# A change to a kernel

A Trainium2 kernel in Tile for eight cores. Each change is traced through the code before it is run; then its result is given, and at the end why.

## The inputs

From the reference program:

~~~python
D_MODEL = 1024
BATCH = 1
SEQ = 1024
DEPTH = 1
N_ATTN_HEADS = 8
HEAD_DIM = 64
ATTN_WIDTH = N_ATTN_HEADS * HEAD_DIM
N_CONV_GROUPS = 8
CONV_GROUP_DIM = 64
CONV_WIDTH = N_CONV_GROUPS * CONV_GROUP_DIM
CONV_KSIZE = 3
D_FF = 2816
Q_BLOCK = 128
N_SUBLAYERS = 3
N_MOD = 3
EPS = 1e-6
FFN_RES_WEIGHT = 0.5
MIX_IN_WIDTH = 3 * CONV_WIDTH + 3 * ATTN_WIDTH + 2 * D_MODEL
kernel_name = "hybrid_shortconv_stickbreaking_macaron_block"
_drawn_inputs = setup_float32
def setup_float32(seed: int = 0) -> dict:
    key = jax.random.key(0)
    ks = jax.random.split(key, 24)
    f32 = jnp.float32
    L, D = DEPTH, D_MODEL
    def nrm(k, shape, s):
        return jax.random.normal(k, shape, f32) * s
    return {
        "x": nrm(ks[0], (BATCH, SEQ, D), 1.0),
        "c": nrm(ks[1], (BATCH, D), 1.0),
        "w_ada": nrm(ks[2], (L, D, N_SUBLAYERS * N_MOD * D), 0.5 * D ** -0.5),
        "b_ada": nrm(ks[3], (L, N_SUBLAYERS * N_MOD * D), 0.02),
        "norm1_g": 1.0 + nrm(ks[4], (L, D), 0.02),
        "ffn1_w_gu": nrm(ks[5], (L, D, 2 * D_FF), D ** -0.5),
        "ffn1_w_down": nrm(ks[6], (L, D_FF, D), D_FF ** -0.5),
        "norm2_g": 1.0 + nrm(ks[7], (L, D), 0.02),
        "w_mix_in": nrm(ks[8], (L, D, MIX_IN_WIDTH), D ** -0.5),
        "b_merge": nrm(ks[9], (L, 2, D), 0.02),
        "conv_w": nrm(ks[10], (L, CONV_KSIZE, CONV_WIDTH), CONV_KSIZE ** -0.5),
        "w_conv_out": nrm(ks[11], (L, CONV_WIDTH, D), CONV_WIDTH ** -0.5),
        "w_attn_out": nrm(ks[12], (L, ATTN_WIDTH, D), ATTN_WIDTH ** -0.5),
        "w_out": nrm(ks[13], (L, D, D), D ** -0.5),
        "norm3_g": 1.0 + nrm(ks[14], (L, D), 0.02),
        "ffn2_w_gu": nrm(ks[15], (L, D, 2 * D_FF), D ** -0.5),
        "ffn2_w_down": nrm(ks[16], (L, D_FF, D), D_FF ** -0.5),
        "final_g": 1.0 + nrm(ks[17], (D,), 0.02),
    }
def setup_float32(seed=0):
    import zlib
    import numpy as np
    out = dict(_drawn_inputs(seed))
    spreads = {}
    factors = {'norm1_g': 8.0,
     'norm2_g': 7.217,
     'b_merge': 8.0,
     'norm3_g': 64.0,
     'final_g': 8.093,
     'w_attn_out': 3.04}
    for name, (base, spread) in spreads.items():
        noise = np.random.default_rng([zlib.crc32(name.encode()), seed]).standard_normal(out[name].shape)
        drawn = base * np.exp(spread * noise) if base else spread * noise
        out[name] = __import__('jax').numpy.asarray(drawn.astype(out[name].dtype))
    for name, factor in factors.items():
        out[name] = (out[name] * factor).astype(out[name].dtype)
    return out
def setup_inputs():
    return {k: jnp.asarray(v).astype(jnp.bfloat16) for k, v in setup_float32(0).items()}
~~~

## The kernel

This version passes the check below. Parts that the changes do not touch are left out, as marked.

~~~python
import concourse.bass as bass
import concourse.tile as tile
from concourse import mybir
BF = mybir.dt.bfloat16
F32 = mybir.dt.float32
ALU = mybir.AluOpType
AF = mybir.ActivationFunctionType
AX = mybir.AxisListType
GROUPS = [list(range(8))]
ALL = ("core_a", "core_b", "hbm")
P = 128
H = 64
EPS = 1e-6
HS = 2816 // 8
HT = ((0, 128), (128, 128), (256, 96))
NEG = -1.0e30
def input_shard_spec():
    return {
        "x": (None, ALL, None),
        "c": (None, ALL),
        "w_ada": (None, ALL, None),
        "ffn1_w_down": (None, ALL, None),
        "ffn2_w_down": (None, ALL, None),
    }
def kernel(tc, ins, outs):
    nc = tc.nc
# ... lines 27 to 40 stand in the diff
        tc.sbuf_pool(name="ap", bufs=1) as ap,
        tc.sbuf_pool(name="sp", bufs=3) as sp,
        tc.psum_pool(name="pb", bufs=4) as pb,
        tc.psum_pool(name="pa", bufs=2) as pa,
        tc.manual_schedule(engines={mybir.EngineType.PE, mybir.EngineType.Activation, mybir.EngineType.DVE}),
    ):
        def b1(name, shape=None, dt=F32):
            return pb.tile(shape or [P, 512], dt, name=name, tag="b1")
        def b2(name):
            return pa.tile([P, 1024], F32, name=name, tag="b2")
        craw = ap.tile([P, 1], BF, name="craw")
        load(craw[:], ins["c"][0, :].rearrange("(p o) -> p o", o=1))
        xr = ap.tile([P, 1024], BF, name="xr", tag="t0")
        load(xr[:], ins["x"][0, :, :])
        wada = wp.tile([P, 9216], BF, name="wada", tag="Wg")
        load(wada[:, 0:2048], ins["w_ada"][0, :, 0:2048])
        vec = ap.tile([P, P], BF, name="vec")
        load(vec[0:72, :], ins["b_ada"][0, :].rearrange("(j p) -> j p", p=P))
        for i, nm in enumerate(("norm1_g", "norm2_g", "norm3_g")):
            load(vec[72 + 8 * i:80 + 8 * i, :], ins[nm][0, :].rearrange("(j p) -> j p", p=P))
        load(vec[96:112, :], ins["b_merge"][0, :, :].rearrange("t (j p) -> (t j) p", p=P), eng=nc.gpsimd)
        load(vec[112:124, :], ins["conv_w"][0, :, :].rearrange("t (j p) -> (t j) p", p=P), eng=nc.gpsimd)
        fgr = ap.tile([8, P], BF, name="fgr")
        load(fgr[:], ins["final_g"][:].rearrange("(j p) -> j p", p=P), eng=nc.gpsimd)
        def load_gu(nm, tag, depth=0):
            w = wp.tile([P, 8, 2, HS], BF, name=nm + "_s", tag=tag)
            src = ins[nm][0, :, :].rearrange("(k p) (g n) -> p k g n", p=P, g=2)
            for k in range(8):
                load(w[:, k, :, :], src[:, k, :, bass.ds(pid * HS, HS)], depth)
            return w
        def load_dn(nm, tag, depth=0):
            w = wp.tile([P, 3, 1024], BF, name=nm + "_s", tag=tag)
            src = ins[nm][0, :, :]
            for t in range(2):
                load(w[:, t, :], src[t * P:(t + 1) * P, :], depth)
            load(w[0:96, 2, :], src[256:352, :], depth)
            return w
        D = 3
        wgu1 = load_gu("ffn1_w_gu", "wgu1")
        wd1 = load_dn("ffn1_w_down", "wd1", D)
        for i in range(2048, 9216, 1024):
            load(wada[:, i:i + 1024], ins["w_ada"][0, :, i:i + 1024], D)
        ident = ap.tile([P, P], BF, name="ident")
        nc.gpsimd.memset(ident[:], 0.0)
        nc.gpsimd.affine_select(out=ident[:], in_=ident[:], pattern=[[-1, P]], compare_op=ALU.not_equal,
                                fill=1.0, base=0, channel_multiplier=1)
        nhalf = ap.tile([P, 1], F32, name="nhalf")
        nc.vector.memset(nhalf[:], -0.5)
        epst = ap.tile([P, 1], F32, name="epst")
        nc.vector.memset(epst[:], EPS)
        ones = ap.tile([P, P], BF, name="ones")
        nc.vector.memset(ones[:], 1.0)
        neg1 = ap.tile([P, P], BF, name="neg1")
        nc.vector.memset(neg1[:], -1.0)
        zer = ap.tile([P, P], BF, name="zer")
        nc.vector.memset(zer[:], 0.0)
        hsel = ap.tile([P, 2], F32, name="hsel")
        nc.vector.memset(hsel[:], 0.0)
        nc.vector.memset(hsel[0:64, 0:1], 1.0)
        nc.vector.memset(hsel[64:128, 1:2], 1.0)
        hmask = ap.tile([P, 1], F32, name="hmask")
        nc.vector.tensor_copy(hmask[:], hsel[:, bass.ds(pidv % 2, 1)])
        halo = ap.tile([P, 9, 8], F32, name="halo")
        nc.vector.memset(halo[:, 0, :], 0.0)
        tri = ap.tile([P, P], BF, name="tri")
        nc.gpsimd.affine_select(out=tri[:], in_=neg1[:], pattern=[[-1, P]], compare_op=ALU.is_gt,
                                fill=0.0, base=0, channel_multiplier=1)
# ... lines 108 to 113 stand in the diff
        nc.vector.tensor_copy(chl[:, 0:1], cact[:])
        nc.vector.tensor_tensor(chl[:, 1:2], cact[:], chl[:, 0:1], ALU.subtract)
        vecT = ap.tile([P, 124], F32, name="vecT")
        mod = ap.tile([P, 72], F32, name="mod")
        def ada(lo, hi, tag):
            n = hi - lo
            ps = b1("psada" + tag)
            for j in range(lo, hi):
                nc.tensor.matmul(ps[:, 2 * (j - lo):2 * (j - lo) + 2], lhsT=wada[:, j * P:(j + 1) * P], rhs=chl[:],
                                 start=True, stop=True)
            mine = ap.tile([P, n], F32, name="mine" + tag)
            nc.vector.tensor_reduce(mine[:], ps[:, 0:2 * n].rearrange("p (n t) -> p n t", t=2), AX.X, ALU.add)
            every = ap.tile([P, 8, n], F32, name="every" + tag)
            with tc.collective(replica_groups=GROUPS, shared_outs=[every[:]], sems=1, stream="ada" + tag) as cc:
                (recv,) = cc.sems
                inc = cc.remote_dma_broadcast_einops(every[:], mine[:], remote_sem=recv, repeat="R p f -> S p R f")
                cc.wait_inc(recv, inc, acquire=[every[:]])
            return lo, hi, every
        def ada_sum(lo, hi, every):
            red = ap.tile([P, hi - lo], F32, name="red%d" % lo)
            nc.vector.tensor_reduce(red[:], every[:].rearrange("p r f -> p f r"), AX.X, ALU.add)
            nc.vector.tensor_tensor(mod[:, lo:hi], red[:], vecT[:, lo:hi], ALU.add)
        def gscale(i):
            gs = ap.tile([P, 8], F32, name="gs%d" % i)
            nc.vector.scalar_tensor_tensor(gs[:], in0=mod[:, 24 * i + 8:24 * i + 16], scalar=1.0,
                                           in1=vecT[:, 72 + 8 * i:80 + 8 * i], op0=ALU.add, op1=ALU.mult)
            return gs
        def gate_half(i):
            gh = ap.tile([P, 8], F32, name="gh%d" % i)
            nc.vector.tensor_scalar(gh[:], mod[:, 24 * i + 16:24 * i + 24], 0.5, None, ALU.mult)
            return gh
        junk = sp.tile([P, 1024], BF, name="junk", tag="w2", bufs=2)
        ssq = ap.tile([P, 1], F32, name="ssq")
        nc.scalar.activation(junk[:], xr[:], AF.Square, accum_out=ssq[:])
        ms = ap.tile([P, 1], F32, name="ms")
        nc.vector.tensor_scalar(ms[:], ssq[:], 1.0 / 1024, EPS, ALU.mult, ALU.add)
        inv1 = ap.tile([P, 1], F32, name="inv1")
        nc.gpsimd.tensor_tensor(inv1[:], ms[:], nhalf[:], ALU.pow)
        ada_a = ada(0, 16, "a")
        psv = b1("psv", [P, P], BF)
        nc.tensor.transpose(psv[:, 0:124], vec[0:124, :], ident[0:124, 0:124])
        xn = ap.tile([P, 1024], BF, name="xn", tag="t1")
# ... lines 156 to 167 stand in the diff
            nc.tensor.transpose(pst2[:, d * P:(d + 1) * P], xr[:, d * P:(d + 1) * P], ident[:])
        nc.scalar.copy(xT[:].rearrange("p a b -> p (a b)"), pst2[:])
        psf = b1("psf", [P, 8], BF)
        nc.tensor.transpose(psf[:], fgr[:], ident[0:8, 0:8])
        ada_sum(*ada_a)
# ... lines 173 to 178 stand in the diff
                incs = []
                for i in range(chunks):
                    s = slice(i * m, (i + 1) * m)
                    incs.append(cc.remote_dma_broadcast_einops(
                        dst[:, n, s, :, :], src[:, s, n * H:(n + 1) * H], remote_sem=cc.sems[i],
                        repeat="R p k f -> S p k R f"))
                for i in range(chunks):
                    cc.wait_inc(cc.sems[i], incs[i], acquire=[dst[:, n, i * m:(i + 1) * m, :, :]])
        xna = ap.tile([P, 2, 8, 8, H], BF, name="xna", tag="A2")
        for n in range(2):
            gather(xnT, xna, n, 4, "xg%d" % n)
        def mod1(n):
# ... lines 191 to 197 stand in the diff
            return slice(n * H, (n + 1) * H)
        def cols(v, m, f):
            return v.unsqueeze(2).broadcast_to([P, m, f])
        def gate_up(u, wgu, hT, n, t, hook=None):
            h0, hn = HT[t]
            pg, pu = b1("pg"), b1("pu")
            for g, ps in ((0, pg), (1, pu)):
                for k in range(8):
                    nc.tensor.matmul(ps[0:hn, :], lhsT=wgu[:, k, g, h0:h0 + hn],
                                     rhs=u[:, n, k, :, :].rearrange("p r f -> p (r f)"), start=k == 0, stop=k == 7)
                if g == 0 and hook is not None:
                    hook()
# ... lines 210 to 216 stand in the diff
                    pd = b1("pd")
                    for t, (h0, hn) in enumerate(HT):
                        nc.tensor.matmul(pd[:], lhsT=wd[0:hn, t, d * P:(d + 1) * P], rhs=hT[0:hn, t, n, :],
# ... lines 220 to 238 stand in the diff
            f = rs.stop - rs.start
            t = sp.tile([P, 8, f], F32, name="hn", tag="w2", bufs=2)
            nc.vector.tensor_tensor(t[:], h[:, :, rs], cols(gs[:], 8, f), ALU.mult)
            return t
        def inverse_rms(sq, inv, rs, after=None):
            f = rs.stop - rs.start
            pss = b1("pss")
            for d in range(8):
                nc.tensor.matmul(pss[:, 0:f], lhsT=ones[:], rhs=sq[:, d, :], start=d == 0, stop=d == 7)
            rt = sp.tile([P, H], F32, name="rt", tag="rt", bufs=2)
            nc.scalar.activation(rt[:, 0:f], pss[:, 0:f], AF.Sqrt, scale=1.0 / 1024, bias=epst[:])
            if after is not None:
                table(after, rt[:, 0:1])
            nc.vector.reciprocal(inv[:, rs], rt[:, 0:f])
        def modulated(n, t, inv, i, u, m=4):
            for c in range(0, 8, m):
                w = sp.tile([P, m, H], F32, name="mw", tag="ccs", bufs=2)
                nc.vector.tensor_tensor(w[:], t[:, c:c + m, :], inv[:, rows(n)].unsqueeze(1).broadcast_to([P, m, H]), ALU.mult)
                nc.vector.tensor_tensor(u[:, c:c + m, rows(n)], w[:], cols(mod[:, 24 * i + c:24 * i + c + m], m, H), ALU.add)
        h1 = ap.tile([P, 8, P], F32, name="h1", tag="hA")
        u2 = ap.tile([P, 8, P], BF, name="u2", tag="umod")
        inv2 = ap.tile([P, P], F32, name="inv2")
        hT1 = ap.tile([P, 3, 2, 512], BF, name="hT1", tag="hT")
        recv1 = ap.tile([P, 2, 8, 8, H], BF, name="recv1", tag="A4")
        mod1(0)
        for t in range(2):
            gate_up(xna, wgu1, hT1, 0, t)
        mod1(1)
# ... lines 267 to 285 stand in the diff
            load(wcv[:, k, :], wmi[:, k, 0:1536], D)
        wqk = wp.tile([P, 8, 1024], BF, name="wqk", tag="Wqkv_a")
        for k in range(8):
            load(wqk[:, k, :], wmi[:, k, 1536:2560], D)
        wv = wp.tile([P, 8, 512], BF, name="wv", tag="Wqkv_b")
        for k in range(0, 8, 2):
            load(wv[:, k:k + 2, :], wmi[:, k:k + 2, 2560:3072], D)
# ... lines 293 to 311 stand in the diff
                                 rhs=ident[0:124, bias + c:bias + c + 1].broadcast_to([124, H]), start=True, stop=False)
            for k in range(8):
                nc.tensor.matmul(ps[:, c, :], lhsT=w[:, k, c0 + c * P:c0 + (c + 1) * P],
                                 rhs=u2[:, k, rows(n)], start=bias is None and k == 0, stop=k == 7)
        vc = ap.tile([P, 4, P + 2], F32, name="vc")
        cbs = ap.tile([P, 4, P], F32, name="cbs")
        def conv_in(n):
            pcc = b1("pcc", [P, 8, H])
            for c in range(8):
                column(pcc, wcv, 512, c, n)
            ccs = sp.tile([P, 4, H], F32, name="ccs", tag="ccs", bufs=2)
            nc.scalar.copy(ccs[:], pcc[:, 0:4, :])
            pcb = b1("pcb", [P, 4, H])
            for c in range(4):
                column(pcb, wcv, 0, c, n)
            nc.scalar.copy(cbs[:, :, rows(n)], pcb[:])
            return lambda: nc.vector.tensor_tensor(vc[:, :, 2 + n * H:2 + (n + 1) * H], pcc[:, 4:8, :], ccs[:], ALU.mult)
        th = ap.tile([P, 16, P], F32, name="th")
        def gate_steps(n):
            for g in range(2):
                pgt = b1("pgt", [P, 8, H])
                for c in range(8):
                    column(pgt, wgt, g * 1024, c, n, bias=96 + 8 * g)
                    if c == 7:
                        nc.scalar.copy(th[:, 8 * g:8 * g + 8, rows(n)], pgt[:])
                    yield
        def gate_tanh(n):
# ... lines 339 to 353 stand in the diff
        next(qk0)
        sq = new_sq()
        residual(1, recv1, h1, xT, gh1, sq, range(8))
        hs = scaled(h1, gs2, rows(1))
        vc0()
        inverse_rms(sq, inv2, rows(1), AF.Softplus)
        next(qk0)
        modulated(1, hs, inv2, 1, u2)
        next(qk0)
        for _ in qk_in(1):
            pass
        pv = b1("pv")
# ... lines 366 to 372 stand in the diff
        with tc.collective(replica_groups=GROUPS, shared_outs=[qt[:], kt[:], vh[:]], sems=3, stream="qkv") as cc:
            incs = []
            for i, (dst, src) in enumerate(((kt, qks[:, 1, :, :, :]), (qt, qks[:, 0, :, :, :]), (vh, vs[:]))):
                s = src.rearrange("p c t f -> p (c t) f") if i < 2 else src
# ... lines 377 to 382 stand in the diff
        with tc.collective(replica_groups=GROUPS, shared_outs=[halo[:, 1:9, :]], sems=1, stream="halo") as cc:
            i0 = cc.remote_dma_broadcast_einops(halo[:, 1:9, :], hal[:].rearrange("p a b -> p (a b)"),
                                                remote_sem=cc.sems[0], repeat="R p f -> S p R f")
            cc.wait_inc(cc.sems[0], i0, acquire=[halo[:, 1:9, :]])
        qf = qt[:].rearrange("p r f -> p (r f)")
        kz = ap.tile([P, 1024], BF, name="kz", tag="t2")
        nc.vector.tensor_scalar(kz[:], kt[:].rearrange("p r f -> p (r f)"), hmask[:, 0:1], None, ALU.mult)
        vv = ap.tile([P, 8, 2, 64], BF, name="vv")
        for i in range(2):
            nc.vector.tensor_copy(vv[:, :, i, :], vh[:])
        def banks(lo):
            return [(a, b) for a, b in ((lo, 512), (max(lo, 512), 1024)) if a < b]
        def segs(lo):
            return [(lo, lo + P)] + banks(lo + P)
        tris = ap.tile([P, 8192], BF, name="tris", tag="A4")
        spo = [sum(1024 - i * P for i in range(j)) - j * P for j in range(8)]
        sao = [4608 + sum(896 - i * P for i in range(j)) - (j + 1) * P for j in range(7)]
        att = wp.tile([P, 4608 + 4 * 1024], BF, name="att", tag="Wconv")
        def spt(j, a, b):
            return tris[:, spo[j] + a:spo[j] + b]
        def sall(j, a, b):
            return tris[:, sao[j] + a:sao[j] + b]
        def dt(j, a, b):
            return att[:, spo[j] + a:spo[j] + b]
        fill = (x for n in range(2) for x in gate_steps(n))
        for j in range(7, -1, -1):
            lo = j * P
            ps = b2("pz")
            for a, b in segs(lo):
                diag = a == lo
                nc.tensor.matmul(ps[:, a:b], lhsT=kz[:, lo:lo + P], rhs=qf[:, a:b], start=True, stop=not diag)
                if diag:
                    nc.tensor.matmul(ps[:, a:b], lhsT=ident[:], rhs=maskn[:], start=False, stop=True)
            spf = sp.tile([P, 1024], F32, name="spf", tag="spf", bufs=2)
            nc.scalar.activation(spf[:, lo:1024], ps[:, lo:1024], AF.Softplus, scale=0.125)
            nc.vector.scalar_tensor_tensor(dt(j, lo, 1024), in0=ps[:, lo:1024], scalar=0.125, in1=spf[:, lo:1024],
                                           op0=ALU.mult, op1=ALU.subtract)
            nc.gpsimd.tensor_copy(spt(j, lo, 1024), spf[:, lo:1024])
            if j > 0:
                nc.vector.tensor_copy(sall(j - 1, lo, lo + P), spt(j, lo, lo + P))
                if j < 7:
                    nc.vector.tensor_tensor(sall(j - 1, lo + P, 1024), sall(j, lo + P, 1024), spt(j, lo + P, 1024), ALU.add)
# ... lines 425 to 429 left out
        po = [b1("po0"), b1("po1")]
        for n in range(2):
            nc.tensor.matmul(po[n][:], lhsT=zer[:], rhs=qf[:, n * 512:(n + 1) * 512], start=True, stop=False)
        def exponent(j):
            lo = j * P
            ps = b2("pe")
            for a, b in segs(lo):
                nc.tensor.matmul(ps[:, a:b], lhsT=ident[:], rhs=dt(j, a, b), start=True, stop=False)
                if a > lo:
                    nc.tensor.matmul(ps[:, a:b], lhsT=neg1[:], rhs=sall(j, a, b), start=False, stop=False)
                nc.tensor.matmul(ps[:, a:b], lhsT=tri[:], rhs=spt(j, a, b), start=False, stop=True)
            at = att[:, 4608 + (j % 4) * 1024:5632 + (j % 4) * 1024]
            nc.scalar.activation(at[:, lo:1024], ps[:, lo:1024], AF.Exp)
# ... lines 443 to 448 left out
        at = exponent(7)
# ... lines 450 to 455 left out
        nc.vector.tensor_copy(vc[:, :, 0:2], halo[:, bass.ds(pidv, 1), :].rearrange("p o (a b) -> p (o a) b", a=4))
        yc = ap.tile([P, 4, P], BF, name="yc")
        for a in range(4):
            t0 = sp.tile([P, P], F32, name="cv", tag="ccs", bufs=2)
            nc.vector.tensor_scalar(t0[:], vc[:, a, 0:P], vecT[:, 112 + a:113 + a], None, ALU.mult)
            for i in range(1, 3):
                nc.vector.scalar_tensor_tensor(t0[:], in0=vc[:, a, i:P + i], scalar=vecT[:, 112 + 4 * i + a:113 + 4 * i + a],
                                               in1=t0[:], op0=ALU.mult, op1=ALU.add)
            nc.vector.tensor_tensor(yc[:, a, :], cbs[:, a, :], t0[:], ALU.mult)
        def outproj(w, y, n, d0, name):
            ps = b1(name, [P, 4, H])
            for d in range(4):
                for k in range(4):
                    nc.tensor.matmul(ps[:, d, :], lhsT=w[:, k, (d0 + d) * P:(d0 + d + 1) * P], rhs=y[:, k, rows(n)],
                                     start=k == 0, stop=k == 3)
            return ps
        def gated(g, d0, ps, n):
            t = th[:, 8 * g + d0:8 * g + d0 + 4, rows(n)]
            nc.vector.scalar_tensor_tensor(t, in0=t, scalar=1.0, in1=ps[:], op0=ALU.add, op1=ALU.mult)
        def conv_out(n):
            for d0 in (0, 4):
                gated(0, d0, outproj(wco, yc, n, d0, "pya"), n)
        weighted(0, at)
        os_ = ap.tile([P, 8, P], BF, name="os_", tag="t2")
        of = os_[:].rearrange("p a b -> p (a b)")
        nc.scalar.copy(of[:, 0:512], po[0][:])
        nc.vector.tensor_copy(of[:, 512:1024], po[1][:])
        og = ap.tile([P, 8, P], BF, name="og", tag="t0")
        with tc.collective(replica_groups=GROUPS, shared_outs=[og[:]], sems=1, stream="og") as cc:
            i0 = cc.remote_dma_broadcast_einops(og[:], os_[:], remote_sem=cc.sems[0], rearrange="R p S f -> S p R f")
            cc.wait_inc(cc.sems[0], i0, acquire=[og[:]])
        og2 = ap.tile([P, 4, P], BF, name="og2")
        ogv = og[:].rearrange("p (a t) f -> p a t f", t=2)
        conv_out(0)
        nc.vector.tensor_copy(og2[0:64, :, :], ogv[0:64, :, 0, :])
        nc.vector.tensor_copy(og2[64:128, :, :], ogv[64:128, :, 1, :])
        conv_out(1)
        h2 = ap.tile([P, 8, P], F32, name="h2", tag="hB")
        inv3 = ap.tile([P, P], F32, name="inv3")
        u3 = ap.tile([P, 8, P], BF, name="u3", tag="t0")
        u3a = wp.tile([P, 2, 8, 8, H], BF, name="u3a", tag="Wconv")
        mg = ap.tile([P, 8, P], BF, name="mg", tag="t1")
        def merged(n, d0):
            gated(1, d0, outproj(wao, og2, n, d0, "pyb"), n)
            nc.vector.tensor_tensor(mg[:, d0:d0 + 4, rows(n)], th[:, d0:d0 + 4, rows(n)], th[:, 8 + d0:12 + d0, rows(n)], ALU.add)
        hs = [sp.tile([P, 8, H], F32, name="hn", tag="w2", bufs=2) for n in range(2)]
        sqs = [new_sq() for n in range(2)]
        def mixed(n, d0):
            pw = b1("pw", [P, 4, H])
            for d in range(d0, d0 + 4):
# ... lines 506 to 532 stand in the diff
        inv4 = ap.tile([P, P], F32, name="inv4")
        oT = ap.tile([P, 8, P], BF, name="oT", tag="t2")
        oall = [wp.tile([H, 8, 1024], BF, name="oall0", tag="Wg"), wp.tile([32, 8, 1024], BF, name="oall1", tag="Wconv"),
                wp.tile([32, 8, 1024], BF, name="oall2", tag="Wqkv_a")]
        outv = outs[0][0, :, :].rearrange("(r p) d -> p r d", p=P)
        def write_out(i, hf, rs):
# ... lines 539 to 550 stand in the diff
                nc.sync.dma_start(out=outv[rs], in_=oall[i][:])
            return send
        def down4(q, name, between):
            rv = recv2[:, 1, :, :, :].rearrange("p d r f -> p (d r f)")[:, q * 2048:(q + 1) * 2048]
            rv = rv.rearrange("p (c r e f) -> p c r e f", c=4, r=8, e=2)
            with tc.collective(replica_groups=GROUPS, shared_outs=[rv], sems=4, stream=name) as cc:
                incs = []
                for c in range(4):
                    pd = b1("pd")
                    for e in range(2):
                        d = 2 * c + e
                        for t, (h0, hn) in enumerate(HT):
                            nc.tensor.matmul(pd[:, e * 256:(e + 1) * 256], lhsT=wd2[0:hn, t, d * P:(d + 1) * P],
                                             rhs=hT2[0:hn, t, 1, :].rearrange("p (r f) -> p r f", f=H)[:, :, q * 32:(q + 1) * 32],
                                             start=t == 0, stop=t == 2)
                    part = sp.tile([P, 8, 2, 32], BF, name="part", tag="part", bufs=8)
                    nc.scalar.copy(part[:], pd[:].rearrange("p (e r f) -> p r e f", e=2, r=8))
                    incs.append(cc.remote_dma_broadcast_einops(
                        rv[:, c, :, :, :], part[:], remote_sem=cc.sems[c], rearrange="R p S e f -> S p R e f"))
                    between(c)
                for c in range(4):
                    cc.wait_inc(cc.sems[c], incs[c], acquire=[rv[:, c, :, :, :]])
            return rv
        def reduce4(q, rv, c, sq):
            ys = b1("ys", [P, 2, 32])
            rs = slice(H + q * 32, H + (q + 1) * 32)
            for r in range(8):
                nc.tensor.matmul(ys[:].rearrange("p a b -> p (a b)"), lhsT=ident[:], rhs=rv[:, c, r, :, :].rearrange("p e f -> p (e f)"),
                                 start=r == 0, stop=r == 7)
            for e in range(2):
                d = 2 * c + e
                nc.vector.scalar_tensor_tensor(h3[:, d, rs], in0=ys[:, e, :], scalar=gh3[:, d:d + 1],
                                               in1=h2[:, d, rs], op0=ALU.mult, op1=ALU.add)
            nc.scalar.activation(sq[:, 2 * c:2 * c + 2, :], h3[:, 2 * c:2 * c + 2, rs], AF.Square)
        def norm3_rest():
            inverse_rms(sqs[1], inv3, rows(1), AF.Silu)
            modulated(1, hs[1], inv3, 2, u3)
            gather(u3, u3a, 1, 4, "ug1")
        gate_up(u3a, wgu2, hT2, 0, 0, norm3_rest)
        gate_up(u3a, wgu2, hT2, 0, 1)
# ... lines 591 to 613 stand in the diff
~~~

## The check

Each version is built for the chip and then run in the instruction-level simulator with its race detector on. The run must end, and the outputs must be finite and agree with the reference within bounds. A version can fail by a data race, a semaphore race, a deadlock, NaN or inf, wrong values, a read of memory that it has not written, or a refusal by the build. The simulator fills memory that was never written with NaN and refuses most reads of bytes that still belong to an earlier tile. Tile gives a tile its slot at its first write; tiles of one tag take their slots in the order in which the code first writes them, while other ready work may be reordered; a deadlock over slots is found when the kernel is built. The race detector takes semaphore waits and drains, with what follows from them, as order. Queue order serves between TensorE's matmuls and transposes, except in the row-tile case below; on another engine it does not order a compute instruction's write after an earlier compute instruction's read, whatever the distance. It also counts as data races, when nothing orders them, two engines on one PSUM bank and 32-partition quadrant, reads included; two matmuls from different row tiles of one tiling mode into one bank and quadrant; and two Pool instructions in which different Q7 cores both read or both write the same 16 partitions, the cores being counted from each operand's start partition. A wait on an engine's compute instruction covers its earlier compute instructions. Most reads of SBUF or PSUM bytes last written under another tensor's name are refused, padding included.

## Change 1, to the kernel above

~~~diff
--- before.py
+++ after.py
@@ -27,14 +27,17 @@
     pid = nc.sync.partition_id()
     pidv = nc.vector.partition_id()
     paced = []
-    def load(out, in_, depth=0, eng=None):
+    def load(out, in_, depth=0, eng=None, after=None):
         i = (eng or nc.sync).dma_start(out=out, in_=in_)
+        prev = [after] if after is not None else []
         if depth:
             if len(paced) >= depth:
-                tc.add_manual_dep(i.ins, paced[-depth].ins.name,
-                                  mybir.DependencyInfo(mybir.DependencyClass.Sync, mybir.DependencyReason.DATA),
-                                  reason="pace weight loads")
+                prev.append(paced[-depth])
             paced.append(i)
+        for p in prev:
+            tc.add_manual_dep(i.ins, p.ins.name,
+                              mybir.DependencyInfo(mybir.DependencyClass.Sync, mybir.DependencyReason.DATA),
+                              reason="pace weight loads")
         return i
     with (
         tc.sbuf_pool(name="wp", bufs=1) as wp,
@@ -108,6 +111,13 @@
         maskn = ap.tile([P, P], BF, name="maskn")
         nc.gpsimd.affine_select(out=maskn[:], in_=zer[:], pattern=[[1, P]], compare_op=ALU.is_gt,
                                 fill=NEG, base=0, channel_multiplier=-1)
+        scr = ap.tile([P, 1], F32, name="scr")
+        wrm = ap.tile([P, 512], BF, name="wrm", tag="hB")
+        nc.vector.memset(wrm[:], 0.0)
+        def warm(n):
+            ps = b1("warm")
+            for i in range(n):
+                nc.tensor.matmul(ps[:], lhsT=wrm[:, 0:P], rhs=wrm[:], start=True, stop=True)
         cact = ap.tile([P, 1], F32, name="cact")
         nc.scalar.activation(cact[:], craw[:], AF.Silu)
         chl = ap.tile([P, 2], BF, name="chl")
@@ -156,12 +166,12 @@
         nc.vector.tensor_scalar(xn[:], xr[:], inv1[:, 0:1], None, ALU.mult)
         nc.vector.tensor_copy(vecT[:], psv[:, 0:124])
         xnT = ap.tile([P, 8, P], BF, name="xnT", tag="t2")
-        pst = b1("pst", [P, 1024], BF)
-        for d in range(8):
-            nc.tensor.transpose(pst[:, d * P:(d + 1) * P], xn[:, d * P:(d + 1) * P], ident[:])
         xnf = xnT[:].rearrange("p a b -> p (a b)")
-        nc.vector.tensor_copy(xnf[:, 0:512], pst[:, 0:512])
-        nc.scalar.copy(xnf[:, 512:1024], pst[:, 512:1024])
+        for c in range(2):
+            pst = b1("pst", [P, 512], BF)
+            for d in range(4):
+                nc.tensor.transpose(pst[:, d * P:(d + 1) * P], xn[:, (4 * c + d) * P:(4 * c + d + 1) * P], ident[:])
+            (nc.vector.tensor_copy, nc.scalar.copy)[c](xnf[:, c * 512:(c + 1) * 512], pst[:])
         xT = ap.tile([P, 8, P], BF, name="xT")
         pst2 = b1("pst2", [P, 1024], BF)
         for d in range(8):
@@ -173,6 +183,7 @@
         gs1 = gscale(0)
         fgT = ap.tile([P, 8], F32, name="fgT")
         nc.vector.tensor_copy(fgT[:], psf[:])
+        warm(8)
         def gather(src, dst, n, chunks, name):
             m = 8 // chunks
             with tc.collective(replica_groups=GROUPS, shared_outs=[dst[:, n, :, :, :]], sems=chunks, stream=name) as cc:
@@ -191,7 +202,6 @@
             for k in range(8):
                 v = xna[:, n, k, :, :].rearrange("p r f -> p (r f)")
                 nc.vector.tensor_scalar(v, v, gs1[:, k:k + 1], mod[:, k:k + 1], ALU.mult, ALU.add)
-        scr = ap.tile([P, 1], F32, name="scr")
         def table(func, after):
             nc.scalar.activation(scr[0:after.shape[0], :], after, func, scale=0.0, bias=epst[0:after.shape[0], :])
         def rows(n):
@@ -210,7 +220,8 @@
             sg = sp.tile([P, 512], F32, name="sg", tag="spf", bufs=2)
             nc.scalar.activation(sg[0:hn, :], pg[0:hn, :], AF.Silu)
             nc.vector.tensor_tensor(hT[0:hn, t, n, :], pu[0:hn, :], sg[0:hn, :], ALU.mult)
-        def down(hT, wd, recv, n, name):
+        def down(hT, wd, recv, n, name, hooks={}):
+            copies = []
             with tc.collective(replica_groups=GROUPS, shared_outs=[recv[:, n, :, :, :]], sems=8, stream=name) as cc:
                 incs = []
                 for d in range(8):
@@ -220,19 +231,28 @@
                                          start=t == 0, stop=t == 2)
                     part = sp.tile([P, 8, H], BF, name="part", tag="part", bufs=8)
                     pf = part[:].rearrange("p a b -> p (a b)")
-                    nc.scalar.copy(pf, pd[:])
+                    copies.append(nc.scalar.copy(pf, pd[:]))
                     incs.append(cc.remote_dma_broadcast_einops(
                         recv[:, n, d, :, :], part[:], remote_sem=cc.sems[d], rearrange="R p S f -> S p R f"))
+                    if d in hooks:
+                        hooks[d]()
                 for d in range(8):
                     cc.wait_inc(cc.sems[d], incs[d], acquire=[recv[:, n, d, :, :]])
+            return copies
         def residual(n, recv, h, hprev, gh, sq, ds):
-            for d in ds:
-                ysum = sp.tile([P, H], F32, name="ysum", tag="ysum", bufs=2)
-                nc.vector.tensor_reduce(ysum[:], recv[:, n, d, :, :].rearrange("p r f -> p f r"), AX.X, ALU.add)
+            def add(d, ysum):
                 nc.vector.scalar_tensor_tensor(h[:, d, rows(n)], in0=ysum[:], scalar=gh[:, d:d + 1],
                                                in1=hprev[:, d, rows(n)], op0=ALU.mult, op1=ALU.add)
                 if d % 2:
                     nc.scalar.activation(sq[:, d - 1:d + 1, :], h[:, d - 1:d + 1, rows(n)], AF.Square)
+            last = None
+            for d in ds:
+                ysum = sp.tile([P, H], F32, name="ysum", tag="ysum", bufs=2)
+                nc.vector.tensor_reduce(ysum[:], recv[:, n, d, :, :].rearrange("p r f -> p f r"), AX.X, ALU.add)
+                if last is not None:
+                    add(*last)
+                last = (d, ysum)
+            add(*last)
         def new_sq():
             return sp.tile([P, 8, H], BF, name="sq", tag="sq", bufs=2)
         def scaled(h, gs, rs):
@@ -267,19 +287,20 @@
         gate_up(xna, wgu1, hT1, 0, 2)
         ada_b = ada(16, 72, "b")
         down(hT1, wd1, recv1, 0, "d10")
-        gate_up(xna, wgu1, hT1, 1, 0)
         ada_sum(*ada_b)
         gh1, gh2, gh3 = gate_half(0), gate_half(1), gate_half(2)
         gs2, gs3 = gscale(1), gscale(2)
         sq = new_sq()
         residual(0, recv1, h1, xT, gh1, sq, range(0, 4))
+        gate_up(xna, wgu1, hT1, 1, 0)
+        residual(0, recv1, h1, xT, gh1, sq, range(4, 8))
         gate_up(xna, wgu1, hT1, 1, 1)
-        residual(0, recv1, h1, xT, gh1, sq, range(4, 8))
         hs = scaled(h1, gs2, rows(0))
         gate_up(xna, wgu1, hT1, 1, 2)
-        inverse_rms(sq, inv2, rows(0))
-        modulated(0, hs, inv2, 1, u2)
-        down(hT1, wd1, recv1, 1, "d11")
+        def norm2_first():
+            inverse_rms(sq, inv2, rows(0))
+            modulated(0, hs, inv2, 1, u2)
+        copies = down(hT1, wd1, recv1, 1, "d11", {2: norm2_first})
         wmi = ins["w_mix_in"][0, :, :].rearrange("(k p) n -> p k n", p=P)
         wcv = wp.tile([P, 8, 1536], BF, name="wcv", tag="Wconv")
         for k in range(8):
@@ -293,19 +314,8 @@
         wgt = wp.tile([P, 8, 2048], BF, name="wgt", tag="Wg")
         for g in range(2):
             for k in range(8):
-                load(wgt[:, k, g * 1024:(g + 1) * 1024], wmi[:, k, 3072 + g * 1024:4096 + g * 1024], D)
-        woo = ap.tile([P, 2, 4, 1024], BF, name="woo", tag="A2")
-        wco, wao = woo[:, 0, :, :], woo[:, 1, :, :]
-        for w, nm in ((wco, "w_conv_out"), (wao, "w_attn_out")):
-            src = ins[nm][0, :, :].rearrange("(k p) n -> p k n", p=P)
-            for k in range(4):
-                load(w[:, k, :], src[:, k, :], D)
-        wout = [wp.tile([P, 4, 1024], BF, name="wout0", tag="wgu1"), wp.tile([P, 4, 1024], BF, name="wout1", tag="wd1")]
-        src = ins["w_out"][0, :, :].rearrange("(k p) n -> p k n", p=P)
-        for k in range(8):
-            load(wout[k // 4][:, k % 4, :], src[:, k, :], D)
-        wgu2 = load_gu("ffn2_w_gu", "Wqkv_a", D)
-        wd2 = load_dn("ffn2_w_down", "Wqkv_b", D)
+                load(wgt[:, k, g * 1024:(g + 1) * 1024], wmi[:, k, 3072 + g * 1024:4096 + g * 1024], D,
+                     after=copies[6] if (g, k) == (0, 3) else None)
         def column(ps, w, c0, c, n, bias=None):
             if bias is not None:
                 nc.tensor.matmul(ps[:, c, :], lhsT=vec[0:124, :],
@@ -339,15 +349,13 @@
             nc.scalar.activation(th[:, :, rows(n)], th[:, :, rows(n)], AF.Tanh, scale=0.5)
         qks = ap.tile([P, 2, 4, 2, P], BF, name="qks", tag="hB")
         def qk_in(n):
-            pqk = b1("pqk", [P, 8, H])
-            v = pqk[:].rearrange("p (g c) f -> p g c f", g=2)
+            ps = [b1("pqk", [P, 4, H]) for g in range(2)]
             for g in (1, 0):
                 for c in range(4):
-                    column(pqk, wqk, 0, 4 * g + c, n)
+                    column(ps[g], wqk, 512 * g, c, n)
                 yield
-            for t in range(2):
-                nc.scalar.copy(qks[:, 1, :, t, rows(n)], v[:, 1, :, :])
-                nc.vector.tensor_copy(qks[:, 0, :, t, rows(n)], v[:, 0, :, :])
+            nc.scalar.copy(qks[:, 1, :, :, rows(n)], ps[1][:].unsqueeze(2).broadcast_to([P, 4, 2, H]))
+            nc.vector.tensor_copy(qks[:, 0, :, :, rows(n)], ps[0][:].unsqueeze(2).broadcast_to([P, 4, 2, H]))
             yield
         vc0 = conv_in(0)
         qk0 = qk_in(0)
@@ -366,7 +374,7 @@
         for k in range(8):
             nc.tensor.matmul(pv[:], lhsT=u2[:, k, :], rhs=wv[:, k, :], start=k == 0, stop=k == 7)
         vs = ap.tile([P, 8, 64], BF, name="vs")
-        nc.vector.tensor_copy(vs[:].rearrange("p a b -> p (a b)"), pv[:])
+        vsc = nc.vector.tensor_copy(vs[:].rearrange("p a b -> p (a b)"), pv[:])
         qt = ap.tile([P, 8, P], BF, name="qt", tag="t0")
         kt = ap.tile([P, 8, P], BF, name="kt", tag="t1")
         vh = ap.tile([P, 8, 64], BF, name="vh")
@@ -377,6 +385,18 @@
                 incs.append(cc.remote_dma_broadcast_einops(dst[:], s, remote_sem=cc.sems[i], rearrange="R p S f -> S p R f"))
             for i, dst in enumerate((kt, qt, vh)):
                 cc.wait_inc(cc.sems[i], incs[i], acquire=[dst[:]])
+        woo = ap.tile([P, 2, 4, 1024], BF, name="woo", tag="A2")
+        wco, wao = woo[:, 0, :, :], woo[:, 1, :, :]
+        for w, nm in ((wco, "w_conv_out"), (wao, "w_attn_out")):
+            src = ins[nm][0, :, :].rearrange("(k p) n -> p k n", p=P)
+            for k in range(4):
+                load(w[:, k, :], src[:, k, :], D, after=vsc if (nm, k) == ("w_conv_out", 0) else None)
+        wout = [wp.tile([P, 4, 1024], BF, name="wout0", tag="wgu1"), wp.tile([P, 4, 1024], BF, name="wout1", tag="wd1")]
+        src = ins["w_out"][0, :, :].rearrange("(k p) n -> p k n", p=P)
+        for k in range(8):
+            load(wout[k // 4][:, k % 4, :], src[:, k, :], D)
+        wgu2 = load_gu("ffn2_w_gu", "Wqkv_a", D)
+        wd2 = load_dn("ffn2_w_down", "Wqkv_b", D)
         conv_in(1)()
         hal = ap.tile([P, 4, 2], F32, name="hal")
         nc.vector.tensor_copy(hal[:], vc[:, :, P:P + 2])
@@ -506,27 +526,31 @@
                 for k in range(8):
                     nc.tensor.matmul(pw[:, d - d0, :], lhsT=wout[k // 4][:, k % 4, d * P:(d + 1) * P],
                                      rhs=mg[:, k, rows(n)], start=k == 0, stop=k == 7)
+            hd = h2[:, d0:d0 + 4, rows(n)]
             def rest():
                 w = sp.tile([P, 4, H], F32, name="rw", tag="ccs", bufs=2)
-                hd = h2[:, d0:d0 + 4, rows(n)]
                 nc.vector.tensor_tensor(w[:], pw[:], cols(gh2[:, d0:d0 + 4], 4, H), ALU.mult)
                 nc.vector.tensor_tensor(hd, w[:], h1[:, d0:d0 + 4, rows(n)], ALU.add)
                 nc.scalar.activation(sqs[n][:, d0:d0 + 4, :], hd, AF.Square)
+            def scale():
                 nc.vector.tensor_tensor(hs[n][:, d0:d0 + 4, :], hd, cols(gs3[:, d0:d0 + 4], 4, H), ALU.mult)
-            return rest
+            return rest, scale
         for n in range(2):
             for d0 in (0, 4):
                 merged(n, d0)
         table(AF.Sqrt, mg[:, 0, 0:1])
-        mixed(0, 0)()
-        mixed(0, 4)()
-        r0 = mixed(1, 0)
+        ms = [mixed(0, 0), mixed(0, 4)]
+        for i in (0, 1):
+            for f in ms:
+                f[i]()
+        ms = [mixed(1, 0), mixed(1, 4)]
         inverse_rms(sqs[0], inv3, rows(0))
-        r1 = mixed(1, 4)
         modulated(0, hs[0], inv3, 2, u3)
         gather(u3, u3a, 0, 4, "ug0")
-        r0()
-        r1()
+        for i in (0, 1):
+            for f in ms:
+                f[i]()
+        warm(9)
         hT2 = ap.tile([P, 3, 2, 512], BF, name="hT2", tag="hT")
         recv2 = ap.tile([P, 2, 8, 8, H], BF, name="recv2", tag="A4")
         h3 = ap.tile([P, 8, P], F32, name="h3", tag="hA")
@@ -539,12 +563,12 @@
             f = rs.stop - rs.start
             nc.vector.tensor_tensor(oT[:, :, rs], hf[:], inv4[:, rs].unsqueeze(1).broadcast_to([P, 8, f]), ALU.mult)
             def send():
-                pt = b1("pt", [P, 1024], BF)
-                for d in range(8):
-                    nc.tensor.transpose(pt[0:f, d * P:(d + 1) * P], oT[:, d, rs], ident[:])
                 orow = sp.tile([H, 1024], BF, name="orow", tag="w2", bufs=2)
-                nc.vector.tensor_copy(orow[0:f, 0:512], pt[0:f, 0:512])
-                nc.scalar.copy(orow[0:f, 512:1024], pt[0:f, 512:1024])
+                for c in range(2):
+                    pt = b1("pt", [P, 512], BF)
+                    for d in range(4):
+                        nc.tensor.transpose(pt[0:f, d * P:(d + 1) * P], oT[:, 4 * c + d, rs], ident[:])
+                    (nc.vector.tensor_copy, nc.scalar.copy)[c](orow[0:f, c * 512:(c + 1) * 512], pt[0:f, :])
                 with tc.collective(replica_groups=GROUPS, shared_outs=[oall[i][:]], sems=1, stream="out%d" % i) as cc:
                     i0 = cc.remote_dma_broadcast_einops(oall[i][:], orow[0:f, :], remote_sem=cc.sems[0], repeat="R p f -> S p R f")
                     cc.wait_inc(cc.sems[0], i0, acquire=[oall[i][:]])
@@ -591,23 +615,30 @@
         gate_up(u3a, wgu2, hT2, 0, 2)
         down(hT2, wd2, recv2, 0, "d20")
         sq = new_sq()
-        residual(0, recv2, h3, h2, gh3, sq, range(0, 4))
+        residual(0, recv2, h3, h2, gh3, sq, range(0, 8))
+        hf = scaled(h3, fgT, rows(0))
         gate_up(u3a, wgu2, hT2, 1, 0)
-        residual(0, recv2, h3, h2, gh3, sq, range(4, 8))
-        hf = scaled(h3, fgT, rows(0))
-        gate_up(u3a, wgu2, hT2, 1, 1)
         inverse_rms(sq, inv4, rows(0), AF.Silu)
         emit0 = write_out(0, hf, rows(0))
-        gate_up(u3a, wgu2, hT2, 1, 2, emit0)
+        gate_up(u3a, wgu2, hT2, 1, 1, emit0)
+        gate_up(u3a, wgu2, hT2, 1, 2)
         table(AF.Sqrt, hT2[0:96, 2, 1, 0:1])
         sq4 = [sp.tile([P, 8, 32], BF, name="sq4", tag="sq", bufs=2) for q in range(2)]
         ra = down4(0, "d21a", lambda c: None)
-        rb = down4(1, "d21b", lambda c: reduce4(0, ra, c, sq4[0]))
-        for q, rv in ((0, ra), (1, rb)):
-            rs = slice(H + q * 32, H + (q + 1) * 32)
-            if q:
-                for c in range(4):
-                    reduce4(1, rb, c, sq4[1])
-            hf = scaled(h3, fgT, rs)
-            inverse_rms(sq4[q], inv4, rs)
-            write_out(1 + q, hf, rs)()
+        qrs = [slice(H + q * 32, H + (q + 1) * 32) for q in range(2)]
+        def first_reduce(c):
+            for x in ((0,), (1, 2), (3,), ())[c]:
+                reduce4(0, ra, x, sq4[0])
+            if c == 3:
+                inverse_rms(sq4[0], inv4, qrs[0])
+        rb = down4(1, "d21b", first_reduce)
+        hf = scaled(h3, fgT, qrs[0])
+        send = write_out(1, hf, qrs[0])
+        reduce4(1, rb, 0, sq4[1])
+        reduce4(1, rb, 1, sq4[1])
+        send()
+        reduce4(1, rb, 2, sq4[1])
+        reduce4(1, rb, 3, sq4[1])
+        hf = scaled(h3, fgT, qrs[1])
+        inverse_rms(sq4[1], inv4, qrs[1])
+        write_out(2, hf, qrs[1])()
~~~

### Trace

1. The diff in order.
 - `load` gains `after`, a Sync dependency on a given instruction.
 - `scr` moves up. `wrm` [P,512] BF is added in pool `ap` under tag `"hB"`, along with `warm(n)`, which fills one `b1` bank with n matmuls.
 - `pst` becomes two half tiles; `warm(8)` runs after `fgT`.
 - `down` returns its copies and takes `hooks`; `residual` delays each `add` by one trip (tag `ysum`, bufs=2).
 - FFN1's second half is reordered; `norm2_first` runs inside `d11` at d=2.
 - The loads of `woo`, `wout`, `wgu2` and `wd2` move below the qkv collective; `wgt` (0,3) waits on `copies[6]`, and the first `woo` load on `vsc`.
 - `qk_in` uses two `pqk` tiles and broadcast copies.
 - `mixed` returns `rest, scale`; its calls are reordered; `warm(9)` follows.
 - `pt` is split in two; the tail (`down4`, `reduce4`, `write_out`) is reordered.

2. `load`: `prev` holds `after` and, when `depth` is set and three loads are already paced, `paced[-3]`. `paced.append(i)` comes after `paced[-depth]` is read, so the same earlier load is named as before. For `copies[6]`, the waited copy is of `pd` in `d11`, which needs `wd1`, `hT1` and earlier loads, none of them issued behind `wgt` (0,3). For `vsc`, the source is `pv`, from `wv` and `u2`; `wv` is loaded earlier. The moved loads have their first readers (`outproj`, `mixed`, the second FFN) further down. No cycle arises from these two edges.

3. `wrm`: `wrm = ap.tile([P, 512], BF, name="wrm", tag="hB")`, pool `ap` with bufs=1. The write is `nc.vector.memset(wrm[:], 0.0)`, 1024 bytes per partition. The same tag carries `qks` (2·4·2·128·2 = 4096 bytes) and `h2` (8·128·4 = 4096 bytes), so the slot stays at 4096 bytes and adds no space. There is one slot, and three tiles use it in turn: `wrm`, then `qks`, then `h2`.

4. `warm(8)`: eight matmuls with lhsT `wrm[:, 0:P]` [128,128] and rhs [128,512] write 512 fp32 columns, exactly one 2 KiB bank. Each has `start=True`. Nobody reads the bank. They share one engine, and the Trainium skill's TensorE page states that matmuls start and complete in program order, so rewriting the bank is ordered. The operands were set by the memset under the name `wrm`. Legal and initialised.

5. Does the slot `hB` pass from `wrm` to `qks`? The readers of `wrm` are all the calls of `warm`, by closure: `warm(8)` early, and `warm(9)` after the second `for f in ms` loop. No printed line rebinds `wrm`, and the left-out lines are untouched by the change, so they cannot know this new name. The release of `wrm` therefore depends on the ninth matmul of `warm(9)`. The first write of `qks` is `nc.scalar.copy(qks[:, 1, :, :, rows(n)], ...)` in `qk_in(0)`, and it needs that release.

6. Could `warm(9)` run before `qks` is written? PE, Activation and DVE are under `tc.manual_schedule`, so the PE stream keeps the written order. Ahead of `warm(9)` stand the score matmuls with `rhs=qf[:, a:b]`, then `weighted`, `outproj` and `mixed`. `qf` views `qt`, which the `qkv` collective fills from `src = qks[:, 0, :, :, :]`. `kz` comes from `kt`, filled from `qks[:, 1, ...]`.

   The chain is: `qks` copy waits for release of `wrm`; release waits for `warm(9)`; `warm(9)` is queued on PE behind the `pz` matmuls; those wait for `qt` and `kt`; the collective that brings them waits for the `qks` copy. A closed cycle, independent of timings.

7. Does a second route exist even if the PE order were loose? `h2` is the third tile of the tag: its first write is in `rest`, `nc.vector.tensor_tensor(hd, w[:], h1[...], ALU.add)`. That is also written above `warm(9)` and needs `qks` gone first. Reordering `warm(9)` ahead would be necessary, but PE is listed among the manual engines, so the cycle stands.

8. Remaining places, `pst` and `pt`: each half is [P,512] BF, four transposes at columns 0, 128, 256, 384, in one bank. VectorE then reads one tile and ScalarE the other. Separate tiles take separate banks, so no shared quadrant. `orow[0:f]` is filled in both halves before the broadcast.

9. `residual`: trip d=0 writes `ysum`0 and stores `last`; d=1 writes `ysum`1, then `add(0)`; d=2 needs the slot of `ysum`0, whose reader `add(0)` stands before it on the same DVE stream. The middle trips repeat this, and `add(*last)` closes d=3 or d=7. `sq` pairs are squared at odd d after both columns of `h` exist. Two slots suffice.

10. `qk_in`: `ps[1]` is written at the first `next`, `ps[0]` after `inverse_rms`. Live banks at most are `pcc`, `ps[1]`, `pss`, `ps[0]`, within `bufs=4`, and `vc0()` already consumed `pcc`. The broadcast input [P,4,2,H] matches the `qks` slice [P,4,2,64]. ScalarE and VectorE now read different banks.

11. `norm2_first` at d=2 needs `sq` and `hs`, both built before `d11`; `inv2` rows(0) are written before `modulated`. In the tail, `first_reduce` visits chunks 0; 1,2; 3; none, so all eight columns of `sq4[0]` exist before `inverse_rms` at c=3. `write_out(1)` follows `scaled` and that inverse, and `send()` reads `oT` already multiplied. These close.

12. Weighing: the cycle over slot `hB` holds on every schedule and is met when the build places the slots, before any value or race could matter. No other place yielded a fault. The forecast is a deadlock: the first write of `qks` waits for `wrm`, whose last reader in `warm(9)` waits behind work that needs `qks`.

Verdict before the run: it deadlocks (chance of passing: 3 in 100).

### Result

The version deadlocked.

~~~text
concourse.bass_interp.DeadlockException: Deadlock detected!
Tile og_1683 (needed by I-1685, InstRemoteDMABroadcastHostgenTriggerAnt from kernel.py::504) is waiting for a slot of tag 't0' of pool 'ap' (bufs=1); all of that tag's slots are held by qt_1042.
Tile qks_742 (needed by I-961, InstTensorCopy from kernel.py::357) is waiting for a slot of tag 'hB' of pool 'ap' (bufs=1); all of that tag's slots are held by wrm_180.
Tile pv_1031 (needed by I-1032, InstMatmult from kernel.py::375) is waiting for a slot of tag 'b1' of pool 'pb' (bufs=4); all of that tag's slots are held by pqk_844, pqk_845, pqk_963, pqk_964.
If the tiles on a line above must be live at the same time, raise bufs= for their tag or give some of them another tag.
Core 0, ins I-1029, InstTensorCopy from kernel.py::357 deadlocked waiting for instruction I-961, InstTensorCopy from kernel.py::357 to start in instruction I-1029
Core 0, ins I-1030, InstTensorCopy from kernel.py::358 deadlocked waiting for instruction I-962, InstTensorCopy from kernel.py::358 to start in instruction I-1030
Core 0, ins I-1033, InstMatmult from kernel.py::375 deadlocked waiting for instruction I-1032, InstMatmult from kernel.py::375 to start in instruction I-1033
Core 0, ins I-1034, InstMatmult from kernel.py::375 deadlocked waiting for instruction I-1033, InstMatmult from kernel.py::375 to start in instruction I-1034
Core 0, ins I-1041, InstTensorCopy from kernel.py::377 deadlocked waiting for instruction I-1039, InstMatmult from /op
~~~

## Trying a fix

Steps 5 and 6 found this: qks_742, needed by I-961, waits for the 'hB' slot that wrm_180 holds for `warm(9)`. The og, pv and cut instruction lines follow from it. The filler needs zeros outside that slot; `zer` holds them in its own slot, at no space.

~~~diff
--- before.py
+++ after.py
@@ -113,10 +113,8 @@
                                 fill=NEG, base=0, channel_multiplier=-1)
         scr = ap.tile([P, 1], F32, name="scr")
-        wrm = ap.tile([P, 512], BF, name="wrm", tag="hB")
-        nc.vector.memset(wrm[:], 0.0)
         def warm(n):
             ps = b1("warm")
             for i in range(n):
-                nc.tensor.matmul(ps[:], lhsT=wrm[:, 0:P], rhs=wrm[:], start=True, stop=True)
+                nc.tensor.matmul(ps[:], lhsT=zer[:], rhs=zer[:].unsqueeze(1).broadcast_to([P, 4, P]), start=True, stop=True)
         cact = ap.tile([P, 1], F32, name="cact")
         nc.scalar.activation(cact[:], craw[:], AF.Silu)
~~~

Slot 'hB' then passes only from `qks` to `h2`, so the first copy into `qks` waits for no later matmul. `zer` is memset early and never rewritten; reading it four times gives the same 512 zero columns. The new risk is the repeated [P, 4, P] operand against a flat output, though `down4` already feeds a three-dimensional operand that way. A fault hidden in the reordered tail weighs more. Chance of passing: 80 in 100.

The patched version passed the check.

The run confirms that no deadlock remains and the values hold; the patched version was not run on a chip. The patch cures the fault for the check: no read of `wrm` is left to hold slot `hB`. It adds no order that delays `qks`, and both `warm` calls keep their counts and zero products. It gives up only the separate operand tile and its memset. The printed code shows no other place to mend.

## Why change 1 failed

The rule is that a tag with bufs=1 has one slot, and the next tile's first write waits for every reader of the tile that holds it. The message states the first half, and the code's `tc.manual_schedule` keeps those readers in written order on PE. Before the change, the printed lines gave the tag only `qks` and then `h2`, and `qks` is read for the last time by the sends that precede the first write of `h2`.

On a chip. The build stops while the instructions are being ordered, so no program exists and nothing reaches a chip.

The trace in hindsight. The forecast was right for the right cause. Steps 5 and 6 decided it.

Step 6 closes the circle through the scores and the `qkv` collective; the message shows PE stopped sooner, at the first write of `pv`. Both links are real.

Step 10 is false in "Live banks at most are `pcc`, `ps[1]`, `pss`, `ps[0]`": `qk_in(1)` brings two more `pqk` tiles, and the message lists four at once. They pile up because the copies are blocked; the patched version keeps both pairs and passes.

The patched version keeps the code that steps 8, 9 and 11 cleared, so the check found no fault in it.

To carry over. When a new tile joins a bufs=1 tag, find its last reader, closures called later included, and check that this reader does not wait for the next tile of that tag, for example through its data or through work ahead of it on an engine kept in code order.
